# A change to a kernel

A Trainium2 kernel in raw Bass. Each change is traced through the code before it is run; then its result is given, and at the end why.

## The inputs

From the reference program:

~~~python
D_MODEL = 1024
BATCH = 1
SEQ = 256
DEPTH = 2
GRID_W = 64
CTX_LEN = 256
N_MIXERS = 3
MOD_CHUNKS = 6
NORM_EPS = 1e-6
SGU_CHUNK = 128
SGU_WIDTH = 2 * D_MODEL
SGU_GROUPS = 8
SGU_GROUP_DIM = SGU_WIDTH // SGU_GROUPS
POOL_WINDOWS = (2, 4, 8, 16)
POOL_WIDTH = D_MODEL
POOL_GROUPS = len(POOL_WINDOWS)
POOL_GROUP_DIM = POOL_WIDTH // POOL_GROUPS
HEAD_DIM = 128
N_Q_HEADS = D_MODEL // HEAD_DIM
N_KV_HEADS = 2
Q_PER_KV = N_Q_HEADS // N_KV_HEADS
AXIS_DIM = HEAD_DIM // 2
ROPE_THETA = 10000.0
ATTN_BLOCK = 128
PEER_HEADS = 8
PEER_KEYS = 128
PEER_EXPERTS = PEER_KEYS * PEER_KEYS
PEER_TOPK = 16
PEER_QDIM = 256
PEER_HALF = PEER_QDIM // 2
PEER_CHUNK = 128
kernel_name = 'hybrid_diffusion_sgu_pool_gqa_peer'
_drawn_inputs = setup_inputs
def setup_inputs(seed: int = 0) -> dict:
    key = jax.random.key(seed)
    ks = iter(jax.random.split(key, 32))
    def nrm(shape, scale):
        return jax.random.normal(next(ks), shape, jnp.float32) * scale
    d = D_MODEL
    n_sgu = len(range(0, DEPTH, N_MIXERS))
    n_pool = len(range(1, DEPTH, N_MIXERS))
    n_attn = len(range(2, DEPTH, N_MIXERS))
    qkv_w = (N_Q_HEADS + 2 * N_KV_HEADS) * HEAD_DIM
    return {
        'x': nrm((BATCH, SEQ, d), 1.0),
        'c': nrm((BATCH, d), 1.0),
        'ctx': nrm((BATCH, CTX_LEN, d), 1.0),
        'c_ctx': nrm((d,), 1.0),
        'ada_w': nrm((DEPTH, d, MOD_CHUNKS * d), 0.5 * d ** -0.5),
        'ada_b': nrm((DEPTH, MOD_CHUNKS * d), 0.02),
        'norm1_g': 1.0 + nrm((DEPTH, d), 0.05),
        'norm2_g': 1.0 + nrm((DEPTH, d), 0.05),
        'sgu_w_in': nrm((n_sgu, d, 2 * SGU_WIDTH), d ** -0.5),
        'sgu_v_gain': 1.0 + nrm((n_sgu, SGU_WIDTH), 0.05),
        'sgu_w_s': nrm((n_sgu, SGU_GROUPS, SGU_CHUNK, SGU_CHUNK), SGU_CHUNK ** -0.5),
        'sgu_b_s': 1.0 + nrm((n_sgu, SGU_GROUPS, SGU_CHUNK), 0.05),
        'sgu_w_out': nrm((n_sgu, SGU_WIDTH, d), SGU_WIDTH ** -0.5),
        'pool_w_in': nrm((n_pool, d, POOL_WIDTH), d ** -0.5),
        'pool_w_grp': nrm((n_pool, POOL_GROUPS, POOL_GROUP_DIM, POOL_GROUP_DIM), POOL_GROUP_DIM ** -0.5),
        'pool_scale': 1.0 + nrm((n_pool, POOL_WIDTH), 0.05),
        'pool_w_out': nrm((n_pool, POOL_WIDTH, d), POOL_WIDTH ** -0.5),
        'attn_w_qkv': nrm((n_attn, d, qkv_w), d ** -0.5),
        'attn_q_gain': 1.0 + nrm((n_attn, HEAD_DIM), 0.05),
        'attn_k_gain': 1.0 + nrm((n_attn, HEAD_DIM), 0.05),
        'attn_w_o': nrm((n_attn, N_Q_HEADS * HEAD_DIM, d), (N_Q_HEADS * HEAD_DIM) ** -0.5),
        'peer_w_q': nrm((DEPTH, d, PEER_HEADS * PEER_QDIM), d ** -0.5),
        'peer_k1': nrm((DEPTH, PEER_HEADS, PEER_KEYS, PEER_HALF), PEER_HALF ** -0.5),
        'peer_k2': nrm((DEPTH, PEER_HEADS, PEER_KEYS, PEER_HALF), PEER_HALF ** -0.5),
        'peer_u': nrm((DEPTH, PEER_EXPERTS, d), d ** -0.5),
        'peer_v': nrm((DEPTH, PEER_EXPERTS, d), PEER_HEADS ** -0.5),
        'final_gain': 1.0 + nrm((d,), 0.05),
    }
def setup_inputs(seed=0):
    import zlib
    import numpy as np
    out = dict(_drawn_inputs(seed))
    spreads = {}
    factors = {'norm2_g': 2.966, 'sgu_v_gain': 4.01, 'sgu_b_s': 4.168, 'pool_scale': 4.04}
    for name, (base, spread) in spreads.items():
        noise = np.random.default_rng([zlib.crc32(name.encode()), seed]).standard_normal(out[name].shape)
        drawn = base * np.exp(spread * noise) if base else spread * noise
        out[name] = __import__('jax').numpy.asarray(drawn.astype(out[name].dtype))
    for name, factor in factors.items():
        out[name] = (out[name] * factor).astype(out[name].dtype)
    return out
~~~

## The kernel

This version passes the check below. Parts that the changes do not touch are left out, as marked.

~~~python
from contextlib import ExitStack
import concourse.bass as bass
import numpy as np
from concourse import mybir
P = 128
D = 1024
KT = D // P
T = 256
TT = T // P
LAYERS = 2
CHUNKS = 6
EPS = 1e-6
SGU_W = 2048
SGU_FT = SGU_W // P
# ... lines 15 to 22 left out
RAW = 4
BANKS = 4
HALF = 512
BAND = KEYS // 2
# ... lines 27 to 32 left out
BASE = {}
TOTAL = 0
for _name, _layer, _tiles in STREAM:
    BASE[_name, _layer] = TOTAL
    TOTAL += _tiles
def build(nc, xt_d, c_d, ada_d, adab_d, n1_d, n2_d, fg_d, w_in_d, vg_d, ws_d, bs_d, w_out_d, p_in_d, p_grp_d,
# ... lines 39 to 43 left out
    stream_dram = {("w_v", 0): w_in_d[SGU_FT:2 * SGU_FT], ("w_u", 0): w_in_d[0:SGU_FT], ("w_out", 0): w_out_d,
                   ("p_in", 1): p_in_d, ("p_out", 1): p_out_d}
    for layer in range(LAYERS):
# ... lines 47 to 49 left out
    ctx = ExitStack()
    with ctx:
        def sb(name, shape, dt=fp32, at=None):
            return (at or ctx).enter_context(nc.sbuf_tensor(name, shape, dt))
        def sem(name):
            return ctx.enter_context(nc.semaphore(name))
        XT = sb("XT", [P, KT, T])
        with ExitStack() as one:
            raw = [sb(f"raw{s}", [P, KT * P], at=one) for s in range(RAW)]
        wL = [sb(f"wL{s}", [P, KT * P], f32r) for s in range(RAW)]
        wH = [sb(f"wH{s}", [P, KT * P], f32r) for s in range(RAW)]
# ... lines 61 to 64 left out
        hH, hL = hX[:, :, 0, :], hX[:, :, 1, :]
# ... lines 66 to 71 left out
        with ExitStack() as one:
            oneE = sb("oneE", [P, GRP, BAND], fp16, at=one)
            oneA0 = sb("oneA0", [P, GRP, 2, BAND], fp16, at=one)
            selK = sb("selK", [P, 2, T, 2], bf16, at=one)
        with ExitStack() as one:
            iota = sb("iota", [P, KEYS], at=one)
# ... lines 78 to 85 stand in the diff
        adab = sb("adab", [P, LAYERS * CHUNKS * KT])
        n1 = sb("n1", [P, LAYERS * KT])
        n2 = sb("n2", [P, LAYERS * KT])
        fg = sb("fg", [P, KT])
        vg = sb("vg", [P, SGU_FT])
        ps = sb("ps", [P, KT])
        csT = sb("csT", [P, KT])
        gs = sb("gs", [P, 5, KT])
        eps = sb("eps", [P, 1])
        mean_w = sb("mean_w", [P, P])
        ident = sb("ident", [P, P])
# ... lines 97 to 101 left out
        inv = sb("inv", [P, TT])
        cond = sb("cond", [P, D])
        selG = sb("selG", [P, T, 2, 2], fp16)
        with ExitStack() as mix:
            UV = sb("UV", [P, 32, T], at=mix)
# ... lines 107 to 109 left out
            sq = sb("sq", [P, KT, T], at=mix)
# ... lines 111 to 118 left out
        with ExitStack() as ad:
            ada_f = [sb(f"ada_f{x}", [P, D], at=ad) for x in range(16)]
        with ExitStack() as ad:
            sb("under_ada_m", [P, 112 * T], at=ad)
            ada_m = [sb(f"ada_m{x}", [P, D], at=ad) for x in range(4)]
# ... lines 124 to 141 left out
            zsum = sb("zsum", [P, TT * HEADS], at=tk)
        with ExitStack() as rr:
            R = sb("R", [P, EXP_TILES, T], at=rr)
        with ExitStack() as oo:
# ... lines 146 to 152 stand in the diff
        s_keys = sem("s_keys")
        s_small = sem("s_small")
        s_const = sem("s_const")
        s_silu = sem("s_silu")
# ... lines 157 to 159 left out
        s_hl = sem("s_hl")
        s_sum = sem("s_sum")
        s_query = sem("s_query")
        s_query_sum = sem("s_query_sum")
# ... lines 164 to 170 stand in the diff
        s_l0 = sem("s_l0")
        s_l1 = sem("s_l1")
        s_low = sem("s_low")
        s_low_p = sem("s_low_p")
        s_pe = sem("s_pe")
# ... lines 176 to 182 left out
        s_rstd = sem("s_rstd")
        s_first_l = sem("s_first_l")
        s_xn = sem("s_xn")
        s_hf = sem("s_hf")
        s_hH = sem("s_hH")
        s_hin = sem("s_hin")
# ... lines 189 to 193 left out
        s_sv = sem("s_sv")
# ... lines 195 to 226 left out
        def modcol(layer, chunk, j=0, n=KT):
            at = (layer * CHUNKS + chunk) * KT + j
            return mod[:, at:at + n]
# ... lines 230 to 234 left out
        small_loads = [(n2[:, :], n2_d), (fg[:, :], fg_d), (vg[:, :], vg_d), (ps[:, :], ps_d), (bs[:, :, :], bs_d),
                       (ws[:, :, :], ws_d)]
        BIAS, SMALL = 16 * len(bias_loads), 16 * len(small_loads)
        NORMS = 2 * LAYERS + 1
        ADA_FRONT, ADA_U0, ADA_V0, ADA_U1 = 2 * KT, 5 * KT, 6 * KT, 11 * KT
# ... lines 240 to 247 stand in the diff
        QUERY_NARROW, QUERY_WIDE = 3, 13
        ACT_PER_LAYER = QUERY_NARROW + EXP_TILES
        SEARCH = BAND
# ... lines 251 to 268 left out
        def _(sp):
            def load(src, base, i, s, first=False):
                if not first:
                    sp.wait_ge(s_pe, 4 * i + (base + s - 3))
                tile = src[s] if first else src[ds(4 * i + s, 1)]
                sp.dma_start(raw[s % RAW][:, :], tile).then_inc(s_raw[s % RAW], 16)
            def load_ada(place, m):
                sp.wait_ge(s_acc, m - len(place) + 1)
# ... lines 277 to 313 stand in the diff
                src, base = stream_dram[name, layer], BASE[name, layer]
                done = 0
                if name == "w_q":
                    for s in range(4):
                        load(src, base, 0, s)
                    if layer == 0:
                        sp.wait_ge(s_mixed, SGU_FT)
                    else:
                        sp.wait_ge(s_pooled, PG)
                    sp.wait_ge(s_raw[0], 4 * base + 16)
                    sp.dma_start(spare[:, :], src[4]).then_inc(s_raw[0], 16)
# ... lines 325 to 351 left out
            for p in range(4):
                sp.wait_ge(s_hf, p + 1)
                sp.dma_start(out_d[:, 2 * p:2 * p + 2, :], hf[:, 2 * p:2 * p + 2, :]).then_inc(s_out, 16)
            sp.wait_ge(s_out, 64)
        @block.gpsimd
        def _(pool):
            pool.memset(ident[:, :], 0.0).then_inc(s_const, 1)
            pool.memset(mean_w[:, :], 1.0 / D).then_inc(s_const, 1)
# ... lines 360 to 363 left out
            pool.affine_select(out=ident[:, :], in_=ident[:, :], compare_op=ALU.not_equal, fill=1.0, base=0,
                               pattern=[[-1, P]], channel_multiplier=1).then_inc(s_const, 1)
            def low_second(base, i, s, n=1, place=None):
# ... lines 367 to 372 stand in the diff
                    nc.gpsimd.tensor_tensor(wL[t % RAW][:, at:at + HALF], raw[t % RAW][:, at:at + HALF],
                                            wH[t % RAW][:, at:at + HALF].bitcast(fp32), ALU.subtract).then_inc(s_first_l, 1)
            def low_whole(base, i, s):
                pool.wait_ge(s_h, 4 * i + (base + s + 1))
                nc.gpsimd.tensor_tensor(wL[s % RAW][:, :], raw[s % RAW][:, :], wH[s % RAW][:, :].bitcast(fp32),
                                        ALU.subtract).then_inc(s_low_p, 1)
# ... lines 379 to 393 stand in the diff
                    pool.wait_ge(s_l1, BASE["w_q", 1] - HALVES[1])
                for t in range(16):
                    low_second(BASE["w_q", layer], 0, t, place=spare if t == 4 else None)
                with pool.Fori(0, SEARCH // 4) as i:
                    for s in range(4):
                        low_whole(end, i, s)
                if layer == 0:
                    pool.wait_ge(s_h, BASE["p_in", 1] + 3)
                    pool.wait_ge(s_acc, ADA_U1)
                    pool.dma_start(UV[:, 0:8, :], p_grp_d).then_inc(s_late, 16)
                    pool.wait_ge(s_pe, BASE["v", 0] + 116)
# ... lines 405 to 407 left out
        def _(act):
            def split_high(base, i, s, place=None):
                act.wait_ge(s_raw[s % RAW], 16 * i + (base + s) // 4 * 16 + 16)
                nc.scalar.activation(wH[s % RAW][:, :], (place or raw[s % RAW])[:, :], ACT.Copy).then_inc(s_h, 1)
            def ahead(base, i, s):
                split_high(base, i, s + 3)
# ... lines 414 to 419 left out
            def high_h(n, k):
                act.wait_ge(s_xn, KT * n + k + 1)
                nc.scalar.activation(hH[:, k, :], sq[:, k, :], ACT.Identity,
                                     bias=modcol(n // 2, 3 * (n % 2), k, 1)).then_inc(s_hH, 1)
# ... lines 424 to 430 left out
            def gated_high(f, count):
                act.wait_ge(s_gf, count)
                nc.scalar.activation(gH[:, f, :], UV[:, SGU_FT + f, :], ACT.Copy).then_inc(s_gH, 1)
# ... lines 434 to 437 left out
            for dst, src in bias_loads:
                act.dma_start(dst, src).then_inc(s_bias, 16)
            act.wait_ge(s_first, 16)
            nc.scalar.activation(csT[:, :], csT[:, :], ACT.Silu).then_inc(s_silu, 1)
            act.wait_ge(s_const, 5)
# ... lines 443 to 473 stand in the diff
                    def tokens_squared(g):
                        for c in range(TT):
                            act.wait_ge(s_bank_a, 4 + 4 * g + 2 * c + 2)
# ... lines 477 to 491 stand in the diff
                            tokens_squared(3)
                            act.wait_ge(s_ssq, 1)
                            nc.scalar.activation(vstd[:, :], ssum[:, :], ACT.Sqrt, bias=eps[:, :], scale=1.0 / SGU_W)\
                                .then_inc(s_vstd, 1)
                        ahead(W_U, t // 4, t % 4)
                        act.wait_ge(s_pe, W_U + t + 1)
                        nc.scalar.activation(UV[:, t, :], ring[t % 4][:, 0:T], ACT.Gelu).then_inc(s_bank_a, 1)
                        for f in HIGH_AT.get(t, ()):
                            gated_high(f, f + 1)
                    gated_high(14, 15)
# ... lines 502 to 507 stand in the diff
                                ahead(W_OUT, j // 2, 2 * (j % 2) + kk)
                            if j == 0 and kk:
                                warm_root()
# ... lines 511 to 515 left out
                else:
# ... lines 517 to 522 left out
                    def tile_out(j):
                        act.wait_ge(s_pe, base + j + 1)
# ... lines 525 to 639 left out
                last = BAND // 4 - 1
# ... lines 641 to 657 left out
                last = BAND // 4 - 1
# ... lines 659 to 676 left out
                for tt in range(TT):
                    nc.scalar.activation(otok[:, tt, 0:512], O[2 * tt][:, :], ACT.Copy).then_inc(s_oc_a, 1)
                act.wait_ge(s_pe, base + EXP_TILES)
                nc.scalar.activation(otok[:, 1, 512:1024], O[3][:, :], ACT.Copy).then_inc(s_oc_a, 1)
# ... lines 681 to 685 left out
        def _(dve):
            steps = [0]
            def step(ins):
                steps[0] += 1
                ins.then_inc(s_vstep, 1)
                return steps[0]
# ... lines 692 to 700 stand in the diff
                                        ALU.subtract).then_inc(s_l0, 4)
            def low_tile(base, i, s):
                dve.wait_ge(s_h, 4 * i + (base + s + 1))
                nc.vector.tensor_tensor(wL[s % RAW][:, :], raw[s % RAW][:, :], wH[s % RAW][:, :].bitcast(fp32),
                                        ALU.subtract).then_inc(s_low, 1)
            def ahead(base, i, s):
                low_first(base, i, s + 2)
            def ahead_whole(base, i, s):
                low_tile(base, i, s + 2)
# ... lines 710 to 721 stand in the diff
                last = step(nc.vector.tensor_tensor(mod[:, lo:hi], mod[:, lo:hi], adab[:, lo:hi], ALU.add))
                after(last)
                if unit is not None:
                    last = step(nc.vector.tensor_scalar(mod[:, lo:hi], mod[:, lo:hi], unit, None, ALU.mult))
                for m in norms:
                    gain = (n1, n2)[m % 2]
                    last = step(nc.vector.scalar_tensor_tensor(gs[:, m, :], modcol(m // 2, 3 * (m % 2) + 1), 1.0,
                                                               gain[:, m // 2 * KT:m // 2 * KT + KT], ALU.add, ALU.mult))
                after(last)
            def inverse_root(n):
                dve.wait_ge(s_std, TT * (n + 1))
                nc.vector.reciprocal(inv[:, :], std[:, :]).then_inc(s_inv, 1)
            def scaled(n, k):
                nc.vector.scalar_tensor_tensor(sq[:, k, :], XT[:, k, :], gs[:, n, k:k + 1], O[2][:, 0:T], ALU.mult,
                                               ALU.mult).then_inc(s_xn, 1)
            def low_h(n, k):
                dve.wait_ge(s_hH, KT * n + k + 1)
                nc.vector.scalar_tensor_tensor(hL[:, k, :], sq[:, k, :], modcol(n // 2, 3 * (n % 2), k, 1),
                                               hH[:, k, :].bitcast(fp32), ALU.add, ALU.subtract).then_inc(s_hin, 1)
            def norm(n):
                inverse_root(n)
                dve.wait_ge(s_rstd, n + 1)
                if n == NORMS - 1:
                    for k in range(KT):
                        ins = nc.vector.scalar_tensor_tensor(hf[:, k, :], XT[:, k, :], fg[:, k:k + 1], O[2][:, 0:T], ALU.mult,
# ... lines 747 to 765 left out
            def window_ready(g):
                def ends(row):
                    return row.rearrange("p (b e) -> p b e", e=PAD)[:, 0:T // PAD:T // PAD - 1, :]
                place, hi_t, lo_t = window(0), ends(window(1)), ends(window(2))
# ... lines 770 to 776 left out
                after(step(nc.vector.tensor_scalar(lo_t, ends(place), -half, 0.0, ALU.add, ALU.max)))
                after(step(nc.vector.tensor_tensor(hi_t, hi_t, lo_t, ALU.subtract)))
                step(nc.vector.reciprocal(ends(window(3 + g)), hi_t))
            nc.vector.memset(tick[:, 1:2], 0.0).then_inc(s_bank_v, 4)
            nc.vector.memset(tick[:, 2:3], 0.0).then_inc(s_bank_a, 4)
# ... lines 782 to 810 stand in the diff
                if layer == 0:
                    m = ADA_FRONT
                    def gate_tile(f):
                        dve.wait_ge(s_mixed, f + 1)
                        g = f // (SGU_FT // SGU_G)
                        nc.vector.scalar_tensor_tensor(
                            hf[:, f % 8, :].rearrange("p (c t) -> p c t", c=TT),
                            O[f % 4][:, 0:T].rearrange("p (c t) -> p c t", c=TT), vg[:, f:f + 1],
                            bs[:, g:g + 1, :].to_broadcast([P, TT, P]), ALU.mult, ALU.add).then_inc(s_sv, 1)
                    def gate_by(f):
                        dve.wait_ge(s_sv, f + 1)
                        dve.wait_ge(s_bank_a, 4 + SGU_FT + f + 1)
                        nc.vector.tensor_tensor(UV[:, SGU_FT + f, :], hf[:, f % 8, :], UV[:, f, :], ALU.mult)\
                            .then_inc(s_gf, 1)
                    def gated_low(f):
                        dve.wait_ge(s_gH, f + 1)
# ... lines 827 to 834 stand in the diff
                            dve.wait_ge(s_vc, 8)
                            nc.vector.tensor_reduce(ssum[:, :], ssq[:, :].rearrange("p (c f) -> p c f", c=TT), AX.X,
                                                    ALU.add).then_inc(s_ssq, 1)
                        if t == 1:
                            dve.wait_ge(s_small, SMALL)
                            dve.wait_ge(s_vstd, 1)
                            after(step(nc.vector.reciprocal(ssum[:, :], vstd[:, :])))
                            for c in range(TT):
                                nc.vector.tensor_scalar(wsn[:, c, :], ws[:, :, :].rearrange("p g t -> p (g t)"),
                                                        ssum[:, c:c + 1], None, ALU.mult).then_inc(s_vn, 1)
# ... lines 845 to 852 left out
                        for f in LOW_AT.get(t, ()):
                            gated_low(f)
                    gate_by(14)
# ... lines 856 to 870 stand in the diff
                        dve.wait_ge(s_pe, W_OUT + 4 * (j // 2) + 3 + j % 2)
                        residual(0, 2, j, ring[j % 4]).then_inc(s_bank_v, 1)
                else:
# ... lines 874 to 879 left out
                    def pooled_low(n):
                        dve.wait_ge(s_gH, SGU_FT + n + 1)
                        f = POOL_ORDER[n]
                        nc.vector.scalar_tensor_tensor(gL[:, n, :], pool_bank(n)[:, 0:T], ps[:, f:f + 1],
                                                       gH[:, n, :].bitcast(fp32), ALU.mult, ALU.subtract).then_inc(s_gL, 1)
# ... lines 885 to 1180 left out
                dve.wait_ge(s_pe, base + EXP_TILES)
                nc.vector.tensor_copy(otok[:, 0, 512:1024], O[1][:, :]).then_inc(s_oc_v, 1)
                for j in range(KT):
                    if j % 2 == 0:
                        dve.wait_ge(s_ot, layer * 4 + j // 2 + 1)
                    residual(layer, 5, j, ring[j // 2], j % 2).then_inc(s_res, 1)
# ... lines 1187 to 1190 left out
        def _(pe):
            mm = nc.tensor.matmul
            def tile_product(base, i, s, bank, xH, xL, k0=0, first=True, last=True, pairs=None, whole=None, by_pool=None):
                if whole is not None:
                    pe.wait_ge(s_low, 4 * i + (base - WHOLE[whole] + s + 1))
# ... lines 1196 to 1202 stand in the diff
                    a, b = wH[s % RAW][:, k * P:k * P + P], wL[s % RAW][:, k * P:k * P + P]
                    mm(bank[:, 0:T], a, xH[:, k0 + k, :], start=(first and k == 0), stop=False)
                    mm(bank[:, 0:T], a, xL[:, k0 + k, :], start=False, stop=False)
                    ins = mm(bank[:, 0:T], b, xH[:, k0 + k, :], start=False, stop=(last and k == KT - 1))
                ins.then_inc(s_pe, 1)
            def first_tiles(base, n, emptied, before, count):
                def high(t, k):
                    mm(ring[t][:, 0:T], wH[t][:, k * P:k * P + P], hH[:, k, :], start=(k == 0), stop=False)
                    mm(ring[t][:, 0:T], wL[t][:, k * P:k * P + P], hH[:, k, :], start=False, stop=False)
                def low(t, k):
                    ins = mm(ring[t][:, 0:T], wH[t][:, k * P:k * P + P], hL[:, k, :], start=False, stop=(k == KT - 1))
                    if k == KT - 1:
                        ins.then_inc(s_pe, 1)
                def weights(half, tiles):
                    pe.wait_ge((s_l0, s_l1)[half], base - HALVES[base >= BASE["p_in", 1]] + tiles)
                for t in range(count):
                    pe.wait_ge(emptied, before + t + 1)
                for k in range(KT):
# ... lines 1221 to 1230 left out
                    pe.wait_ge(s_hin, KT * n + k + 1)
                    for t in range(2):
                        low(t, k)
                if count > 2:
                    weights(1, 3)
                    for k in range(4, KT):
                        high(2, k)
                        low(2, k)
            def gate_block(g, s, kk):
# ... lines 1240 to 1250 stand in the diff
                    mm(gate_bank(g, tt)[:, :], a, low, start=False, stop=False)
                if g == 0:
                    pe.wait_ge(s_hin, k + 1)
                for tt in range(TT):
                    ins = mm(gate_bank(g, tt)[:, :], hL[:, k, tt * P:tt * P + P], high, start=False, stop=(k == KT - 1))
                if kk:
                    ins.then_inc(s_pe, 1)
            def stage(name, layer, emptied, before, lo=0, hi=None, **made):
                base = BASE[name, layer]
                tiles = {n: t for n, l, t in STREAM}[name]
                with pe.Fori(lo // 4, (tiles if hi is None else hi) // 4) as i:
                    for s in range(4):
                        pe.wait_ge(emptied, 4 * i + (before + s + 1))
                        tile_product(base, i, s, ring[s], hH, hL, **made)
            def mean(n, j):
                pe.wait_ge(s_sq, KT * n + j + 1)
                for tt in range(TT):
# ... lines 1268 to 1277 stand in the diff
                for _ in range(n):
                    mm((ring[3] if bank is None else bank)[:, 0:P], mean_w[:, :], ident[:, :], start=True, stop=True)
            def mix_tile(f):
                if f == 0:
                    pe.wait_ge(s_vn, TT)
                if f >= 4:
                    pe.wait_ge(s_sv, f - 3)
                for c in range(TT):
                    ins = mm(O[f % 4][:, c * P:c * P + P], vtok[:, c, f * P:f * P + P],
                             wsn[:, c, f // (SGU_FT // SGU_G) * P:f // (SGU_FT // SGU_G) * P + P], start=True, stop=True)
                ins.then_inc(s_mixed, 1)
            def group_product(n):
# ... lines 1290 to 1296 left out
                for kk in range(2):
                    at, k = (2 * f + kk) * P, f // 2 * 2 + kk
                    ins = mm(pool_bank(n)[:, 0:T], wg[:, at:at + P], vtok[:, 0, k * T:k * T + T],
                             start=(kk == 0), stop=(kk == 1))
                ins.then_inc(s_pg, 1)
            def scores(layer, j):
# ... lines 1303 to 1309 left out
                for tt in range(TT):
                    ins = mm(score_bank(b, tt)[:, j % 4 * P:j % 4 * P + P], UV[:, j, tt * P:tt * P + P],
                             keys[:, j % 2, j // 2, :], start=True, stop=True)
                    if j % 4 == 3:
                        ins.then_inc(s_sc, 1)
# ... lines 1315 to 1321 stand in the diff
            keep_clock(6)
# ... lines 1323 to 1337 stand in the diff
                        for f in MIX_AT.get(t, ()):
                            mix_tile(f)
                    for t in range(2 * KT):
                        i, s = t // 4, t % 4
                        j, kk = 2 * i + s % 2, s // 2
# ... lines 1343 to 1350 left out
                        if t == 13:
                            pe.wait_ge(s_sv, SGU_FT)
                else:
# ... lines 1354 to 1356 left out
                    def out_blocks(j, lo, hi):
                        for k in range(lo, hi):
# ... lines 1359 to 1365 left out
                            ins = mm(ring[j % 4][:, 0:T], b, gH[:, k, :], start=False, stop=(k == KT - 1))
# ... lines 1367 to 1389 left out
                    for j in range(2, KT):
                        pe.wait_ge(s_bank_v, 2 * KT + j + 1)
                        tile_product(BASE["p_out", 1], j // 4, j % 4, ring[j % 4], gH, gL)
                        mean(3, j - 2)
                if layer == 0:
# ... lines 1395 to 1400 stand in the diff
                spread(n)
                keep_clock(5)
                before = ACT_EVACS + ACT_PER_LAYER * layer + QUERY_NARROW
# ... lines 1404 to 1408 left out
                def query_product(i, s):
                    base, bank = BASE["w_q", layer], ring[s]
                    for k in range(KT):
                        if k % 4 == 0:
                            pe.wait_ge((s_l0, s_l1)[k // 4], base - HALVES[layer] + 4 * i + s + 1)
                        mm(bank[:, :], wH[s][:, k * P:k * P + P], hX[:, k, :, :].rearrange("p two t -> p (two t)"),
                           start=(k == 0), stop=False)
                        ins = mm(bank[:, 0:T], wL[s][:, k * P:k * P + P], hH[:, k, :], start=False, stop=(k == KT - 1))
                    ins.then_inc(s_pe, 1)
                first_tiles(BASE["w_q", layer], n, s_bank_a, before - QUERY_NARROW, QUERY_NARROW)
# ... lines 1419 to 1426 left out
                def grids(i, x, band):
                    pe.wait_ge(s_one, 2 * i + ((2 * layer + band) * NGRP + x + 1))
                    for t in range(GRP):
                        grid = (O, ring)[band][x][:, t * BAND:(t + 1) * BAND]
                        for part in range(2):
                            ins = mm(grid, oneB[x][:, t, :], oneA[x][:, t, part, :], start=(part == 0), stop=(part == 1))
                    ins.then_inc(s_grid, 1)
                def wide_product(base, i, s, bank, lows, made):
                    pe.wait_ge(lows, 4 * i + (base - made + s + 1))
                    for k in range(KT):
                        mm(bank[:, :], wH[s][:, k * P:k * P + P], hX[:, k, :, :].rearrange("p two t -> p (two t)"),
                           start=(k == 0), stop=False)
                        ins = mm(bank[:, 0:T], wL[s][:, k * P:k * P + P], hH[:, k, :], start=False, stop=(k == KT - 1))
# ... lines 1440 to 1451 left out
                for a in range(3):
                    for tt in range(TT):
                        ins = nc.tensor.transpose(O[a][:, tt * P:tt * P + P], sel[:, a, tt, :], ident[:, :])
# ... lines 1455 to 1473 left out
                def values(i, s, first=False, last=False):
                    pe.wait_ge(s_gL2, 4 * i + (layer * EXP_TILES + s + 1))
                    pe.wait_ge(s_low, 4 * i + (base - WHOLE[layer] + s + 1))
                    for half in range(2):
                        high = wH[s][:, half * HALF:half * HALF + HALF]
                        low = wL[s][:, half * HALF:half * HALF + HALF]
                        for tt in range(TT):
# ... lines 1481 to 1485 left out
                            ins = mm(o[:, :], b, high, start=False, stop=last)
# ... lines 1487 to 1508 left out
                for j in range(KT):
# ... lines 1510 to 1514 left out
                    for tt in range(TT):
                        ins = nc.tensor.transpose(ring[j // 2][:, (j % 2) * T + tt * P:(j % 2) * T + tt * P + P],
                                                  otok[:, tt, j * P:j * P + P], ident[:, :])
                    if j % 2:
                        ins.then_inc(s_ot, 1)
# ... lines 1520 to 1526 left out
def tiles_of(w, n_in):
    n = w.shape[-1]
    w = w.reshape(n_in, KT, P, n // P, P).transpose(3, 0, 2, 1, 4)
    return np.ascontiguousarray(w.reshape(n // P * n_in, P, KT * P))
def kernel(**inputs):
    import concourse.bacc as bacc
    from concourse.bass_utils import run_bass_kernel_spmd
# ... lines 1534 to 1540 stand in the diff
        "ada": np.ascontiguousarray(a["ada_w"].reshape(LAYERS, D, CHUNKS, KT, P).transpose(0, 2, 3, 4, 1)
                                    .reshape(LAYERS * CHUNKS * KT, P, D)),
        "adab": cols(a["ada_b"]),
        "n1": cols(a["norm1_g"]),
# ... lines 1545 to 1557 left out
        "w_q": np.stack([tiles_of(a["peer_w_q"][i], 1) for i in range(LAYERS)]),
# ... lines 1559 to 1571 left out
~~~

## The check

Each version is built for the chip and then run in the instruction-level simulator with its race detector on. The run must end, and the outputs must be finite and agree with the reference within bounds. A version can fail by a data race, a semaphore race, a deadlock, NaN or inf, wrong values, a read of memory that it has not written, or a refusal by the build. The simulator fills memory that was never written with NaN and refuses most reads of bytes that still belong to an earlier tile. The race detector takes semaphore waits and drains, with what follows from them, as order. Queue order serves between TensorE's matmuls and transposes, except in the row-tile case below; on another engine it does not order a compute instruction's write after an earlier compute instruction's read, whatever the distance. It also counts as data races, when nothing orders them, two engines on one PSUM bank and 32-partition quadrant, reads included; two matmuls from different row tiles of one tiling mode into one bank and quadrant; and two Pool instructions in which different Q7 cores both read or both write the same 16 partitions, the cores being counted from each operand's start partition. A wait on an engine's compute instruction covers its earlier compute instructions. Most reads of SBUF or PSUM bytes last written under another tensor's name are refused, padding included.

## Change 1, to the kernel above

~~~diff
--- before.py
+++ after.py
@@ -78,8 +78,6 @@
         shared = sb("shared", [P, 5 * T])
         with ExitStack() as one:
             gate_rest = sb("gate_rest", [P, T], at=one)
-        with ExitStack() as one:
-            rows = sb("rows", [P, T], at=one)
         oneA = [oneA0, sb("oneA1", [P, GRP, 2, BAND], fp16)]
         iota_b = sb("iota_b", [P, KEYS], bf16)
         mod = sb("mod", [P, LAYERS * CHUNKS * KT])
@@ -146,7 +144,9 @@
             sb("under_otok", [P, 88 * T], at=oo)
             otok = sb("otok", [P, TT, D], at=oo)
         ring = [ctx.enter_context(nc.psum_tensor(f"ring{b}", [P, 512], fp32)) for b in range(BANKS)]
-        O = [ctx.enter_context(nc.psum_tensor(f"O{b}", [P, 512], fp32)) for b in range(4)]
+        O = [ctx.enter_context(nc.psum_tensor(f"O{b}", [P, 512], fp32)) for b in range(2)]
+        O23 = ctx.enter_context(nc.psum_tensor("O23", [P, D], fp32))
+        O += [O23[:, 0:HALF], O23[:, HALF:]]
         s_first = sem("s_first")
         s_bias = sem("s_bias")
         s_x = sem("s_x")
@@ -164,7 +164,7 @@
         s_acc = sem("s_acc")
         s_row = sem("s_row")
         s_cond = sem("s_cond")
-        s_rows = sem("s_rows")
+        s_filled = sem("s_filled")
         s_shift = sem("s_shift")
         s_raw = [sem(f"s_raw{x}") for x in range(RAW)]
         s_h = sem("s_h")
@@ -240,8 +240,9 @@
         ADA_U = (ADA_U0, ADA_U1)
         ADA_END = 12 * KT
         ADA_SLOTS = tuple(s for s in range(12) if s % 3 < 2)
-        ADA_TILES = 12
-        FRONT_P = (0, 1, 3)
+        OUT_ADA = (1, 1, 1, 1, 2, 1, 2, 1, 1, 1, 1, 1, 1, 1, 0, 0)
+        BLOCK_GROUPS = 3
+        BLOCK_TILES = 4 * BLOCK_GROUPS
         V_LO, V_HI = BAND, 124
         W_V, W_U, W_OUT = BASE["w_v", 0], BASE["w_u", 0], BASE["w_out", 0]
         ACT_EVACS = 32
@@ -277,37 +278,41 @@
                 sp.dma_start(place[m % len(place)][:, :], ada_d[m]).then_inc(s_ada[m % 4], 16)
             def load_front(n):
                 sp.dma_start(ada_f[n][:, :], ada_d[n // 2 + (KT, 0)[n % 2]]).then_inc(s_front[n], 16)
+            def load_gate(t):
+                load(stream_dram["w_v", 0], 0, t // 4, t % 4, first=(t < 4))
             def load_ada_v(x, k):
                 sp.wait_ge(s_acc, KT * x + (ADA_V0 + k - 3))
                 sp.dma_start(ada_v[k % 4][:, :], ada_d[ds(KT * x + (ADA_V0 + k), 1)]).then_inc(s_ada[k % 4], 16)
             sp.dma_start(csT[:, :], c_d).then_inc(s_first, 16)
             sp.dma_start(XT[:, :, :], xt_d).then_inc(s_x, 16)
             for g in range(4):
-                for n in range(4):
-                    if (g, n) == (0, 0):
-                        load(stream_dram["w_v", 0], 0, 0, 0, first=True)
-                    load_front(4 * g + n)
-                    if g and n == 1:
-                        load(stream_dram["w_v", 0], 0, g, 0)
-                        load(stream_dram["w_v", 0], 0, g, 1)
-                    if g == 0 and n == 1:
-                        load(stream_dram["w_v", 0], 0, 0, 1, first=True)
-                for t in (2, 3):
-                    load(stream_dram["w_v", 0], 0, g, t, first=(g == 0))
+                if g == 0:
+                    load(stream_dram["w_v", 0], 0, 0, 0, first=True)
+                load_front(4 * g)
+                load_front(4 * g + 1)
+                if g == 0:
+                    load(stream_dram["w_v", 0], 0, 0, 1, first=True)
+                else:
+                    load_gate(3 * g)
+                    load_gate(3 * g + 1)
+                load_front(4 * g + 2)
+                load_front(4 * g + 3)
+                load_gate(3 * g + 2)
+            for t in range(BLOCK_TILES, 16):
+                load_gate(t)
+            for dst, src in small_loads:
+                sp.dma_start(dst, src).then_inc(s_small, 16)
             m = ADA_FRONT
             for t in range(16):
                 load(stream_dram["w_u", 0], W_U, t // 4, t % 4)
-                if t == 0:
-                    for dst, src in small_loads:
-                        sp.dma_start(dst, src).then_inc(s_small, 16)
-                if t < ADA_TILES:
+                if t < 8 or t > 11:
                     load_ada(ada_m, m)
                     m += 1
             sp.dma_start(keys[:, 0], k1_d[0]).then_inc(s_keys, 16)
             sp.dma_start(keys[:, 1], k2_d[0]).then_inc(s_keys, 16)
             for t in range(16):
                 load(stream_dram["w_out", 0], W_OUT, t // 4, t % 4)
-                if t < ADA_TILES:
+                if t < 12:
                     load_ada(ada_m, m)
                     m += 1
             for name, layer, tiles in STREAM[3:]:
@@ -367,6 +372,9 @@
                 pool.wait_ge(s_h, 4 * i + (base + s + 1))
                 nc.gpsimd.tensor_tensor(wL[s % RAW][:, HALF:], (place or raw[s % RAW])[:, HALF:],
                                         wH[s % RAW][:, HALF:].bitcast(fp32), ALU.subtract).then_inc(s_l1, n)
+            def low_out(i, s, n=1):
+                pool.wait_ge(s_h, 4 * i + (W_OUT + s + 1))
+                nc.gpsimd.tensor_tensor(wL[s][:, :], raw[s][:, :], wH[s][:, :].bitcast(fp32), ALU.subtract).then_inc(s_l1, n)
             def front_low(t):
                 pool.wait_ge(s_h, t + 1)
                 for at in (0, HALF):
@@ -379,15 +387,14 @@
             for layer in range(LAYERS):
                 base, end = (0, BASE["p_in", 1])[layer], BASE["u", layer]
                 if layer == 0:
-                    for g in range(4):
-                        for s in FRONT_P:
-                            front_low(4 * g + s)
-                    low_second(W_U, 0, 0, W_U + 1)
+                    for t in range(BLOCK_TILES):
+                        front_low(t)
+                    low_out(0, 0, W_OUT + 1)
                     for s in range(1, 4):
-                        low_second(W_U, 0, s)
-                    with pool.Fori(W_U // 4 + 1, (BASE["w_q", 0] - base) // 4) as i:
+                        low_out(0, s)
+                    with pool.Fori(1, 4) as i:
                         for s in range(4):
-                            low_second(base, i, s)
+                            low_out(i, s)
                 else:
                     for s in range(4):
                         low_second(base, 0, s)
@@ -443,31 +450,28 @@
             warm_root()
             for x in range(2):
                 act.wait_ge(s_row, x + 1)
-                nc.scalar.activation(cond[:, x * HALF:x * HALF + HALF], ring[x][:, :], ACT.Copy).then_inc(s_cond, 1)
+                nc.scalar.activation(cond[:, x * HALF:x * HALF + HALF], O[2 + x][:, :], ACT.Copy).then_inc(s_cond, 1)
             act.wait_ge(s_x, 16)
             for j in range(KT):
                 square(j)
             root(0)
             split_high(W_V, 0, 0)
-            act.wait_ge(s_rstd, 1)
-            nc.scalar.activation(rows[:, :], O[2][:, 0:T], ACT.Copy).then_inc(s_rows, 1)
             def front_h(k):
-                act.wait_ge(s_shift, k + 1)
-                high_h(0, k)
+                act.wait_ge(s_xn, k + 1)
+                nc.scalar.activation(hH[:, k, :], sq[:, k, :], ACT.Copy).then_inc(s_hH, 1)
             for g in range(4):
                 front_h(2 * g)
                 if g:
-                    split_high(W_V, g, 0)
-                split_high(W_V, g, 1)
+                    split_high(W_V, 0, 3 * g)
+                split_high(W_V, 0, 3 * g + 1)
                 front_h(2 * g + 1)
-                split_high(W_V, g, 2)
-                split_high(W_V, g, 3)
+                split_high(W_V, 0, 3 * g + 2)
                 if g == 2:
                     warm()
             for layer in range(LAYERS):
                 if layer == 0:
                     def tokens_out(g):
-                        act.wait_ge(s_pe, W_V + 12 + g + 1)
+                        act.wait_ge(s_pe, (10, 11, 12, 16)[g])
                         for c in range(TT):
                             nc.scalar.activation(vtok[:, c, g * HALF:g * HALF + HALF], gate_bank(g, c)[:, :], ACT.Gelu)\
                                 .then_inc(s_bank_a, 2)
@@ -477,15 +481,16 @@
                             nc.scalar.activation((sq, hf)[c][:, 2 * g:2 * g + 2, :].rearrange("p a b -> p (a b)"),
                                                  vtok[:, c, g * HALF:g * HALF + HALF], ACT.Square,
                                                  accum_out=ssq[:, 4 * c + g:4 * c + g + 1]).then_inc(s_vc, 1)
+                    split_high(W_V, 3, 0)
                     tokens_out(0)
-                    split_high(W_U, 0, 0)
-                    tokens_squared(0)
+                    split_high(W_V, 3, 1)
                     tokens_out(1)
-                    split_high(W_U, 0, 1)
-                    tokens_squared(1)
+                    split_high(W_V, 3, 2)
                     tokens_out(2)
-                    split_high(W_U, 0, 2)
-                    tokens_squared(2)
+                    split_high(W_V, 3, 3)
+                    for g in range(3):
+                        tokens_squared(g)
+                        split_high(W_U, 0, g)
                     tokens_out(3)
                     for t in range(16):
                         if t == 0:
@@ -502,6 +507,9 @@
                     ahead(W_OUT, 0, 0)
                     gated_high(15, 16)
                     act.wait_ge(s_small, SMALL)
+                    act.wait_ge(s_sv, SGU_FT)
+                    for x in range(2):
+                        nc.scalar.activation(O[2 + x][:, :], cond[:, x * HALF:x * HALF + HALF], ACT.Copy).then_inc(s_filled, 1)
                     for j in range(KT):
                         for kk in range(2):
                             if 0 < 2 * j + kk < 15:
@@ -692,9 +700,13 @@
             def after(n):
                 dve.wait_ge(s_vstep, n)
             def low_first(base, i, s, n=1, place=None):
+                width = D if base < W_OUT and base + 4 * i + s < W_OUT else HALF
                 dve.wait_ge(s_h, 4 * i + (base + s + 1))
-                nc.vector.tensor_tensor(wL[s % RAW][:, 0:HALF], (place or raw[s % RAW])[:, 0:HALF],
-                                        wH[s % RAW][:, 0:HALF].bitcast(fp32), ALU.subtract).then_inc(s_l0, n)
+                nc.vector.tensor_tensor(wL[s % RAW][:, 0:width], (place or raw[s % RAW])[:, 0:width],
+                                        wH[s % RAW][:, 0:width].bitcast(fp32), ALU.subtract).then_inc(s_l0, n)
+            def front_rest(k):
+                dve.wait_ge(s_hH, k + 1)
+                nc.vector.tensor_tensor(hL[:, k, :], sq[:, k, :], hH[:, k, :].bitcast(fp32), ALU.subtract).then_inc(s_hin, 1)
             def front_low(t):
                 dve.wait_ge(s_h, t + 1)
                 nc.vector.tensor_tensor(wL[t % RAW][:, :], raw[t % RAW][:, :], wH[t % RAW][:, :].bitcast(fp32),
@@ -710,12 +722,16 @@
             def add_ada(tile, at):
                 nc.vector.scalar_tensor_tensor(tile[:, :], tile[:, :], 1.0, cond[:, :], ALU.mult, ALU.mult,
                                                accum_out=mod[:, at:at + 1]).then_inc(s_acc, 1)
+            def add_ada_psum(tile, at):
+                both = O23[:, :]
+                nc.vector.scalar_tensor_tensor(tile[:, :], tile[:, :], 1.0, both, ALU.mult, ALU.mult,
+                                               accum_out=mod[:, at:at + 1]).then_inc(s_acc, 1)
             def ada_front(n):
                 dve.wait_ge(s_front[n], 16)
-                add_ada(ada_f[n], n // 2 + (KT, 0)[n % 2])
-            def ada_tile(place, m):
+                add_ada_psum(ada_f[n], n // 2 + (KT, 0)[n % 2])
+            def ada_tile(place, m, psum=False):
                 dve.wait_ge(s_ada[m % 4], 16 * ((m - ADA_FRONT) // 4 + 1))
-                add_ada(place[m % len(place)], m)
+                (add_ada_psum if psum else add_ada)(place[m % len(place)], m)
             def modulations(lo_chunk, hi_chunk, norms, unit=None):
                 lo, hi = lo_chunk * KT, hi_chunk * KT
                 dve.wait_ge(s_acc, hi)
@@ -782,29 +798,29 @@
             dve.wait_ge(s_bias, BIAS)
             after(step(nc.vector.tensor_scalar(adab[:, KT:2 * KT], adab[:, KT:2 * KT], 1.0, None, ALU.add)))
             dve.wait_ge(s_cond, 2)
-            dve.wait_ge(s_x, 16)
             for k in range(KT):
                 ada_front(2 * k)
                 if k == 0:
                     inverse_root(0)
                 else:
-                    low_h(0, k - 1)
-                    if k % 2 == 0:
-                        front_low(2 * k - 2)
+                    front_rest(k - 1)
                 dve.wait_ge(s_acc, 2 * k + 1)
-                scale = step(nc.vector.scalar_tensor_tensor(gs[:, 0, k:k + 1], modcol(0, 1, k, 1), adab[:, KT + k:KT + k + 1],
-                                                            n1[:, k:k + 1], ALU.add, ALU.mult))
+                step(nc.vector.scalar_tensor_tensor(gs[:, 0, k:k + 1], modcol(0, 1, k, 1), adab[:, KT + k:KT + k + 1],
+                                                    n1[:, k:k + 1], ALU.add, ALU.mult))
                 ada_front(2 * k + 1)
                 if k == 0:
-                    dve.wait_ge(s_rows, 1)
-                after(scale)
-                nc.vector.scalar_tensor_tensor(sq[:, k, :], XT[:, k, :], gs[:, 0, k:k + 1], rows[:, :], ALU.mult,
-                                               ALU.mult).then_inc(s_xn, 1)
+                    dve.wait_ge(s_x, 16)
+                    dve.wait_ge(s_rstd, 1)
+                    for j in range(KT):
+                        last = step(nc.vector.tensor_tensor(sq[:, j, :], XT[:, j, :], ring[3][:, 0:T], ALU.mult))
+                    after(last)
                 dve.wait_ge(s_acc, 2 * k + 2)
-                nc.vector.tensor_tensor(modcol(0, 0, k, 1), modcol(0, 0, k, 1), adab[:, k:k + 1], ALU.add)\
-                    .then_inc(s_shift, 1)
-            low_h(0, KT - 1)
-            front_low(14)
+                after(step(nc.vector.tensor_tensor(modcol(0, 0, k, 1), modcol(0, 0, k, 1), adab[:, k:k + 1], ALU.add)))
+                nc.vector.tensor_scalar(sq[:, k, :], sq[:, k, :], gs[:, 0, k:k + 1], modcol(0, 0, k, 1), ALU.mult, ALU.add)\
+                    .then_inc(s_xn, 1)
+            front_rest(KT - 1)
+            for t in range(BLOCK_TILES, 16):
+                front_low(t)
             low_first(W_U, 0, 0)
             low_first(W_U, 0, 1)
             for layer in range(LAYERS):
@@ -827,8 +843,9 @@
                         nc.vector.tensor_tensor(gL[:, f, :], UV[:, SGU_FT + f, :], gH[:, f, :].bitcast(fp32),
                                                 ALU.subtract).then_inc(s_gL, 1)
                     for t in range(16):
-                        ahead(W_U, t // 4, t % 4)
-                        if t < ADA_TILES:
+                        if t < 14:
+                            ahead(W_U, t // 4, t % 4)
+                        if t < 8:
                             ada_tile(ada_m, m)
                             m += 1
                         if t == 0:
@@ -856,15 +873,15 @@
                     gated_low(12)
                     gate_by(15)
                     gated_low(13)
-                    ahead(W_OUT, 0, 0)
                     gated_low(14)
                     gated_low(15)
+                    dve.wait_ge(s_filled, 2)
                     for j in range(KT):
                         for s in range(2):
-                            if j or s:
-                                ahead(W_OUT, j // 2, 2 * (j % 2) + s)
-                            if 2 * j + s < ADA_TILES:
-                                ada_tile(ada_m, m)
+                            if j == KT - 1:
+                                low_first(BASE["w_q", 0], 0, s, 17 if s == 0 else 1)
+                            for _ in range(OUT_ADA[2 * j + s]):
+                                ada_tile(ada_m, m, psum=True)
                                 m += 1
                         if j == KT - 1:
                             modulations(3, 5, (1,))
@@ -1196,7 +1213,9 @@
                 if by_pool is not None:
                     pe.wait_ge(s_low_p, 4 * i + (base - BY_POOL[by_pool] + s + 1))
                 for k in range(KT):
-                    if whole is None and by_pool is None and k % 4 == 0:
+                    if base == W_OUT and k == 0:
+                        pe.wait_ge(s_l1, 4 * i + (base + s + 1))
+                    elif whole is None and by_pool is None and base != W_OUT and k % 4 == 0 and (k == 0 or base > W_OUT):
                         pe.wait_ge((s_l0, s_l1)[k // 4], 4 * i + (base - HALVES[base >= BASE["p_in", 1]] + s + 1))
                     if pairs and k % 2 == 0:
                         pe.wait_ge(pairs[0], pairs[1] + pairs[2] * (k // 2 + 1))
@@ -1240,11 +1259,13 @@
                 k = 2 * s + kk
                 if g == 0:
                     pe.wait_ge(s_hH, k + 1)
-                if g in FRONT_P:
-                    pe.wait_ge(s_first_l, 2 * (len(FRONT_P) * s + FRONT_P.index(g)) + kk + 1)
+                n = BLOCK_GROUPS * s + g if g < BLOCK_GROUPS else BLOCK_TILES + s
+                if g < BLOCK_GROUPS:
+                    pe.wait_ge(s_first_l, 2 * n + kk + 1)
                 elif kk == 0:
                     pe.wait_ge(s_l0, 4 * s + 4)
-                high, low = wH[g][:, kk * HALF:kk * HALF + HALF], wL[g][:, kk * HALF:kk * HALF + HALF]
+                high = wH[n % RAW][:, kk * HALF:kk * HALF + HALF]
+                low = wL[n % RAW][:, kk * HALF:kk * HALF + HALF]
                 for tt in range(TT):
                     a = hH[:, k, tt * P:tt * P + P]
                     mm(gate_bank(g, tt)[:, :], a, high, start=(k == 0), stop=False)
@@ -1268,10 +1289,10 @@
                     ins = mm(O[tt][:, 0:P], sq[:, j, tt * P:tt * P + P], mean_w[:, :], start=(j == 0), stop=(j == KT - 1))
                     if j == KT - 1:
                         ins.then_inc(s_ms, 1)
-            def spread(n):
+            def spread(n, bank=None):
                 pe.wait_ge(s_inv, n + 1)
                 for tt in range(TT):
-                    ins = mm(O[2][:, tt * P:tt * P + P], inv[:, tt:tt + 1].to_broadcast([P, P]), ident[:, :],
+                    ins = mm((O[2] if bank is None else bank)[:, tt * P:tt * P + P], inv[:, tt:tt + 1].to_broadcast([P, P]), ident[:, :],
                              start=True, stop=True)
                 ins.then_inc(s_rstd, 1)
             def keep_clock(n, bank=None):
@@ -1315,7 +1336,7 @@
             pe.wait_ge(s_const, 5)
             pe.wait_ge(s_silu, 1)
             for k in range(KT):
-                ins = mm(ring[k // 4][:, k % 4 * P:k % 4 * P + P], csT[:, k:k + 1].to_broadcast([P, P]), ident[:, :],
+                ins = mm(O[2 + k // 4][:, k % 4 * P:k % 4 * P + P], csT[:, k:k + 1].to_broadcast([P, P]), ident[:, :],
                          start=True, stop=True)
                 if k % 4 == 3:
                     ins.then_inc(s_row, 1)
@@ -1323,15 +1344,24 @@
             for j in range(KT):
                 mean(0, j)
             keep_clock(6)
-            spread(0)
-            keep_clock(6)
-            pe.wait_ge(s_cond, 2)
-            pe.wait_ge(s_rows, 1)
+            spread(0, ring[3])
+            keep_clock(8, ring[2])
             for layer in range(LAYERS):
                 if layer == 0:
                     for s in range(4):
-                        for g, kk in ((0, 0), (1, 0), (0, 1), (1, 1), (2, 0), (2, 1), (3, 0), (3, 1)):
-                            gate_block(g, s, kk)
+                        gate_block(0, s, 0)
+                        if s == 0:
+                            pe.wait_ge(s_xn, 1)
+                        gate_block(1, s, 0)
+                        gate_block(0, s, 1)
+                        gate_block(1, s, 1)
+                        gate_block(2, s, 0)
+                        gate_block(2, s, 1)
+                    pe.wait_ge(s_acc, ADA_FRONT)
+                    pe.wait_ge(s_cond, 2)
+                    for s in range(4):
+                        gate_block(3, s, 0)
+                        gate_block(3, s, 1)
                     for t in range(16):
                         pe.wait_ge(s_bank_a, (6, 8, 10, 12)[t] if t < 4 else 16 + t + 1)
                         tile_product(W_U, t // 4, t % 4, ring[t % 4], hH, hL)
@@ -1395,6 +1425,8 @@
                     pe.wait_ge(s_keys, 32)
                 n = 2 * layer + 1
                 mean(n, KT - 2)
+                if layer == 0:
+                    pe.wait_ge(s_acc, ADA_U0)
                 keep_clock(4, O[3])
                 mean(n, KT - 1)
                 keep_clock(4, O[3])
@@ -1534,7 +1566,8 @@
     a = {k: np.asarray(v) for k, v in inputs.items()}
     def cols(w):
         return np.ascontiguousarray(w.reshape(-1, P).T)
-    w_gate = a["sgu_w_in"][0][:, SGU_W:].reshape(4, 2, P, 4, HALF).transpose(0, 3, 2, 1, 4).reshape(SGU_FT, P, KT * P)
+    w_gate = a["sgu_w_in"][0][:, SGU_W:].reshape(4, 2, P, 4, HALF).transpose(0, 3, 2, 1, 4)
+    w_gate = np.concatenate([w_gate[:, 0:3].reshape(12, P, KT * P), w_gate[:, 3].reshape(4, P, KT * P)])
     arrays = {
         "xt": np.ascontiguousarray(a["x"][0].reshape(T, KT, P).transpose(2, 1, 0)),
         "c": cols(a["c"]),
~~~

### Trace

**Step 1. Hunks in order.**
- SBUF: `rows` leaves, an aliased [P, T] tensor.
- PSUM: `O[2]` and `O[3]` become halves of one two-bank tensor `O23`.
- Semaphores: `s_rows` gives way to `s_filled`. Constants: `OUT_ADA`, `BLOCK_GROUPS`=3 and `BLOCK_TILES`=12 replace `ADA_TILES` and `FRONT_P`.
- SP: gate tiles in a new order (`load_gate`), small loads earlier, ada loads in the w_u stream at t<8 or t>11, in w_out at t<12.
- Pool: `low_out` makes whole low parts for w_out; `front_low` runs t=0..11.
- ACT: cond copied from `O[2+x]`; `front_h` copies `sq`; splits 12..15 interleave with `tokens_out`; `O23` is refilled from `cond`, then `s_filled`.
- DVE: `low_first` full width below W_OUT; `front_rest`; `add_ada_psum`; the front loop rewritten; 8 ada tiles in the w_u phase, 16 in the out phase by `OUT_ADA`.
- PE: waits in `tile_product`, `gate_block` numbering, `spread(0, ring[3])`, group 3 last, a wait on `s_acc` before `keep_clock(4, O[3])`.
- Host: `w_gate` puts groups 0-2 first by s, then group 3.

**Step 2. PSUM space and operands.** ring takes 4 banks, O takes 2 and `O23` takes 2, which makes 8. `O23[:, HALF:]` starts at byte 2048 of a tensor that begins at bank 6, so each matmul stays in one bank. `add_ada_psum` has one SBUF and one PSUM tensor input. The Trainium skill's PSUM page allows VectorE one PSUM tensor input, and its advanced-details page says that trn2 can read several banks in one instruction. The operands are legal.

**Step 3. Does anything touch O23 under the front reads?** PE writes `O[2 + k // 4]`, ACT reads after `s_row`, and DVE reads after `dve.wait_ge(s_cond, 2)`. `mean(0, j)` writes O[0] and O[1], `keep_clock` uses ring[3] then ring[2], and `spread` uses ring[3]. Group 3 waits for `pe.wait_ge(s_acc, ADA_FRONT)`, that is 16, the last front read. The body of `gate_bank` is left out. The W_U waits (6, 8, 10, 12) fit ring[0..3] as groups 0 and 1. DVE's eight reads of ring[3] precede `s_xn`=1, for which PE waits before `gate_block(1, 0, 0)`. No conflict shows.

**Step 4. New front arithmetic.** `sq` becomes XT times rstd after `s_x` and `s_rstd`, and `after(last)` covers all eight. For each k, gs is a step and the shift add is a later step under `after`, so both scalars have landed before the `tensor_scalar`. `front_h` waits for `s_xn` k+1, and `front_rest` for `s_hH` k+1. PE had read the old `sq` before `s_rstd`. This is ordered.

**Step 5. Gate tile numbering.** PE completes 3s, 3s+1, 3s+2, and then 12+s. Pool signals 2n+kk+1 on `s_first_l`. For tiles 12..15 DVE adds 4 each to `s_l0` (4, 8, 12, 16), which meets `4 * s + 4`. The host order agrees: 12 tiles by s and g, then 4. `tokens_out` waits 10, 11, 12, 16, which are the last tiles of groups 0..3.

**Step 6. Can the front stall?** `load_gate(4)` waits for `s_pe`≥1. Tile 0 needs `s_hin`≥2, so `front_rest(1)`, which follows `ada_front(4)`; front 4 is queued before `load_gate(4)`. The middle case is `load_gate(7)`, which waits for `s_pe`≥4: tile 3 needs `s_hin`≥4, after `ada_front(8)`, queued already. `load_gate(10)` needs tile 6 and `s_hin`≥6, after `ada_front(12)`, also queued. ACT's `front_h(1)` and `front_h(3)` precede split(5), and split(4) needs only `front_h(1)`. The front moves on.

**Step 7. Ada tile totals.** SP: w_u gives 8+4=12 tiles and w_out 12, so m covers 16..39. DVE: 8 in w_u, then the sum of `OUT_ADA` is 4+2+1+2+1+6=16, total 24. The totals agree with ADA_U0=40. Their timing is a separate question: DVE no longer consumes m=24..27 in the w_u phase.

**Step 8. SP in the w_out stream.** `load_ada` does `sp.wait_ge(s_acc, m - len(place) + 1)`, and `ada_m` has 4 places. In w_u, t=0..7 load m=16..23, and t=12..15 load m=24..27, waiting for `s_acc` 21..24. DVE reaches 16+8=24, so these pass. In w_out, t=0 issues `load` of tile W_OUT+0=32, then `load_ada` with m=28, which waits for `s_acc`≥25. Only after that does SP issue tile 33. The slot of m=28 is that of m=24, so the 25th increment must come from `ada_tile` m=24.

**Step 9. When does DVE run m=24?** In its w_u loop `if t < 8:` ends at m=23. The next `ada_tile` is the one under `OUT_ADA`, after `dve.wait_ge(s_filled, 2)`, and before that come `gate_by(14)` and `gate_by(15)`. Lines 845 to 852 are left out of that loop, but the old printed calls already gave 12+12=24 tiles, exactly ADA_U0 - ADA_FRONT, so no ada tile fits there.

**Step 10. What does ACT need first?** In its w_u loop every t begins with `ahead(W_U, t // 4, t % 4)`, that is `split_high(base, i, s + 3)`.
- t=0 splits tile 19.
- t=13 splits tile 16+13+3=32, which is loaded.
- t=14 has i=3, s+3=5 and waits for `s_raw[1]` ≥ 48 + 21//4*16 + 16 = 144, the ninth load into slot 1, tile 33.

Tile 33 lies behind SP's wait for `s_acc`≥25. The `ahead` comes before the evacuation of t=14, so `s_bank_a` stays at 20+14=34. `gate_by(14)` on DVE waits for 4+16+15=35. DVE therefore stops before `s_filled` and before m=24.

**Step 11. Is there another way out?** The cycle is SP (`s_acc`≥25) → DVE (`gate_by(14)`, `s_bank_a`≥35) → ACT (`s_raw[1]`≥144) → SP. `s_acc` is incremented in the printed code only by `add_ada` and `add_ada_psum`, both on DVE. Were DVE past `gate_by(14)`, the same ring would close again through `s_filled`: ACT fills O23 only after `ahead(W_OUT, 0, 0)`, tile 35, which lies behind `load_ada` of m=28, 29 and 30. No engine speed alters this.

**Step 12. Remaining places.** The refill of O23 waits for `s_sv`≥16, the last DVE read of the mix banks, and the `s_acc`≥40 wait guards `keep_clock(4, O[3])`. `low_first` at full width serves the `s_l0`-only wait for W_U tiles. Pool's first `low_out` waits for `s_h`≥33, tile 32, and adds 33 to `s_l1`, matching `base + s + 1`. None of these fails earlier.

**Step 13. Weighing.** The circular wait is certain on every schedule and is met near the end of the w_u phase, before any output exists. No race was found ahead of it. The forecast is a hang: SP waits for the 25th `s_acc`, ACT for tile 33, DVE for what ACT does at t=14.

Verdict before the run: it deadlocks (chance of passing: 3 in 100).

### Result

The version deadlocked.

~~~text
DeadlockException: Deadlock detected!
simulate(): machine quiescent with 54 timeline(s) still parked — deadlock:
  core 0 I-1192: parked on SemWait { wait: SyncWait { sync_type: semaphore, id: 141, ant_name: Some("s_h"), wait_mode: sem_ge_imm, wait_value: Some(34), wait_reg: None }, receive_overhead_ns: 35 }
  core 0 I-1540: parked on SemWait { wait: SyncWait { sync_type: semaphore, id: 138, ant_name: Some("s_raw1"), wait_mode: sem_ge_imm, wait_value: Some(144), wait_reg: None }, receive_overhead_ns: 8 }
[cut]
~~~

## Trying a fix

Steps 8 to 10 already found it: "s_raw1" at 144 is ACT's split of tile 33, and "s_h" at 34 is Pool's low_out(0, 1) for that tile; the message is cut after these. A repair by the order of SP's loads must bring tiles 33 to 35 ahead of the load of m=28, since the refill of O23 needs tile 35.

~~~diff
--- before.py
+++ after.py
@@ -313,5 +313,5 @@
             for t in range(16):
                 load(stream_dram["w_out", 0], W_OUT, t // 4, t % 4)
-                if t < 12:
+                if 3 <= t < 15:
                     load_ada(ada_m, m)
                     m += 1
~~~

Tiles 32 to 35 now come before any wait for s_acc 25, so ACT can finish the w_u phase's splits, split tile 35 and refill O23. Twelve ada loads remain. Each m=25+t waits for t-2 ada tiles of the out phase; DVE gets these from residuals whose product tiles are loaded already, and no ada tile is read before its load can be issued. The risk is a fault in the out phase, which the hang hid, such as a left-out use of O23. Chance of passing: 80 in 100.

The patched version passed the check.

The run confirms that putting the load of m=28 behind tile 35 opens the ring, and that the later loads do not close it again in the simulator; the patched version was not run on a chip. This is a cure: all twelve loads, the use of `O23` and `OUT_ADA` stay. It gives up queue position: each of the twelve loads is issued three w_out tiles later. No further place to mend shows.

## Why change 1 failed

The deciding rule is queue order: a sequencer blocked on a wait issues nothing behind it. The Trainium skill's DMA page says that a DMA's semaphore wait happens on the issuing sequencer before dispatch.

In the earlier kernel the same placement was protected. DVE took twelve ada tiles in the w_u phase, so `s_acc` reached 28 there, enough for SP to pass its ada waits up to t=3.

A chip would hang too, as the waits can never be satisfied (not run).

The trace in hindsight. The forecast was right, and steps 8 to 11 decided it.

One remark in step 6 was inexact: it says that split(4) needs only `front_h(1)`, but ACT's queue puts `front_h(2)` before the splits of tiles 3 and 4. That call needs `ada_front(5)`, whose load is queued before `load_gate(4)`, so the step's conclusion stands. Step 11's second ring also holds, which is why the ada loads of the patched version start at t=3.

Step 9 touched the left-out lines 845 to 852 and closed them by the count 12+12=24 of the old calls. Step 3 rested partly on the unseen `gate_bank`. The patched version settles the doubts of steps 3 to 6 and 12 for the simulator only.

To carry over. When consumption of a streamed buffer moves to a later phase, recheck every producer wait that reuses its slots: what the same queue holds behind that wait must not be needed to reach the consumer that satisfies it.
